# A change to a kernel

A Trainium2 kernel in Tile. Each change is traced through the code before it is run; then its result is given, and at the end why.

## The inputs

From the reference program:

~~~python
D_MODEL = 1024
BATCH = 1
SEQ = 512
DEPTH = 2
DEC_BATCH = 8
DEC_SEQ = 1
PAST_LEN = 4096
PAGE_SIZE = 128
N_META = 16
HEAD_DIM = 64
D_R = D_MODEL
N_HEADS = D_R // HEAD_DIM
D_C = D_MODEL
CONV_W = 3
LORA_W = 64
LORA_A = 64
LORA_G = 128
D_SHIFT = 3 * D_R + LORA_W + LORA_A + LORA_G
D_PROJ = D_SHIFT + 3 * D_C + 2 * D_MODEL
D_FF = 2816
RMS_EPS = 1e-6
GN_EPS = 64e-5
kernel_name = 'rwkv7_shortconv_macaron_hybrid_step'
_drawn_inputs = setup_inputs
def setup_inputs(seed: int = 0) -> dict:
    key = jax.random.key(seed)
    ks = jax.random.split(key, 28)
    def nrm(k, shape, s):
        return jax.random.normal(k, shape, jnp.float32) * s
    return {
        'x_prompt': nrm(ks[0], (BATCH, SEQ, D_MODEL), 1.0),
        'x_sample': nrm(ks[1], (DEC_BATCH, DEC_SEQ, D_MODEL), 1.0),
        'state_wkv': nrm(ks[2], (DEPTH, DEC_BATCH, N_HEADS, HEAD_DIM, HEAD_DIM), 0.3),
        'state_shift': nrm(ks[3], (DEPTH, DEC_BATCH, D_SHIFT), 1.0),
        'state_conv': nrm(ks[4], (DEPTH, DEC_BATCH, CONV_W - 1, D_C), 1.0),
        'meta_tokens': nrm(ks[5], (N_META, D_MODEL), 1.0),
        'norm_ffn1': 1.0 + nrm(ks[6], (DEPTH, D_MODEL), 0.02),
        'ffn1_w_in': nrm(ks[7], (DEPTH, D_MODEL, 2 * D_FF), D_MODEL ** -0.5),
        'ffn1_w_out': nrm(ks[8], (DEPTH, D_FF, D_MODEL), D_FF ** -0.5),
        'norm_mix': 1.0 + nrm(ks[9], (DEPTH, D_MODEL), 0.02),
        'w_in': nrm(ks[10], (DEPTH, D_MODEL, D_PROJ), D_MODEL ** -0.5),
        'mu_shift': jax.random.uniform(ks[11], (DEPTH, D_SHIFT), jnp.float32),
        'w0': jax.random.uniform(ks[12], (DEPTH, D_R), jnp.float32, minval=-4.0, maxval=1.0),
        'w_w2': nrm(ks[13], (DEPTH, LORA_W, D_R), 0.1 * LORA_W ** -0.5),
        'a0': nrm(ks[14], (DEPTH, D_R), 0.1),
        'w_a2': nrm(ks[15], (DEPTH, LORA_A, D_R), 0.5 * LORA_A ** -0.5),
        'w_g2': nrm(ks[16], (DEPTH, LORA_G, D_R), LORA_G ** -0.5),
        'k_k': 0.85 + nrm(ks[17], (DEPTH, D_R), 0.02),
        'k_a': 1.0 + nrm(ks[18], (DEPTH, D_R), 0.02),
        'r_k': nrm(ks[19], (DEPTH, N_HEADS, HEAD_DIM), 0.1),
        'lnx_w': 1.0 + nrm(ks[20], (DEPTH, D_R), 0.02),
        'lnx_b': nrm(ks[21], (DEPTH, D_R), 0.02),
        'conv_w': nrm(ks[22], (DEPTH, CONV_W, D_C), CONV_W ** -0.5),
        'w_o': nrm(ks[23], (DEPTH, D_MODEL, D_MODEL), D_MODEL ** -0.5),
        'norm_ffn2': 1.0 + nrm(ks[24], (DEPTH, D_MODEL), 0.02),
        'ffn2_w_in': nrm(ks[25], (DEPTH, D_MODEL, 2 * D_FF), D_MODEL ** -0.5),
        'ffn2_w_out': nrm(ks[26], (DEPTH, D_FF, D_MODEL), D_FF ** -0.5),
        'norm_final': 1.0 + nrm(ks[27], (D_MODEL,), 0.02),
    }
def setup_inputs(seed=0):
    import zlib
    import numpy as np
    out = dict(_drawn_inputs(seed))
    spreads = {}
    factors = {'norm_ffn1': 3.418,
     'w_w2': 6.672,
     'k_k': 84.484,
     'lnx_w': 27.487,
     'lnx_b': 27.08,
     'norm_ffn2': 5.359,
     'norm_final': 30.072,
     'r_k': 4.176}
    for name, (base, spread) in spreads.items():
        noise = np.random.default_rng([zlib.crc32(name.encode()), seed]).standard_normal(out[name].shape)
        drawn = base * np.exp(spread * noise) if base else spread * noise
        out[name] = __import__('jax').numpy.asarray(drawn.astype(out[name].dtype))
    for name, factor in factors.items():
        out[name] = (out[name] * factor).astype(out[name].dtype)
    return out
~~~

## The kernel

This version passes the check below. Parts that the changes do not touch are left out, as marked.

~~~python
from contextlib import ExitStack
import concourse.bass as bass
import concourse.tile as tile
from concourse import mybir
F32 = mybir.dt.float32
F32R = mybir.dt.float32r
AF = mybir.ActivationFunctionType
ALU = mybir.AluOpType
AX = mybir.AxisListType
PSUM = bass.MemoryType.PSUM
DRAM = bass.MemoryType.DRAM
P = 128
DEPTH = 2
NMETA = 16
SEQ = 512
L = NMETA + SEQ
NB = 8
NT = L + NB
H2 = NT // 2
KD = 8
FFT = 22
GROUPS = [(0, 8), (8, 8), (16, 6)]
C = 48
NC = L // C
D = 64
QW = 2 * C + D
MW = QW + 2 * C
NMV = 3
RW = C + D
NH = 16
INV_V = ()
FSCHED = [1, 1, 1, 1, 0, 1, 1, 1, 1]
RMS_EPS = 1e-6
GN_EPS = 64e-5
CDEC = 0.6065306597126334
_PC = {}
_o = 0
for _n, _w in (("g1", 8), ("gm", 8), ("g2", 8), ("mu", 26), ("w0", 8), ("a0", 8), ("kk", 8), ("ka", 8),
               ("rk", 8), ("lnw", 8), ("lnb", 8), ("cw", 24)):
    _PC[_n] = (_o, _w)
    _o += _w
NPAR = _o
def v2(ap):
    return ap.rearrange("p (a b) -> p a b", a=2)
def c3(ap):
    return ap.rearrange("p (c t) -> p c t", c=NC)
class Build:
    def __init__(self, ctx, tc, io):
        self.ctx, self.tc, self.nc, self.io = ctx, tc, tc.nc, io
    def consts(self):
        nc, tc = self.nc, self.tc
        cp = self.cp = self.ctx.enter_context(tc.tile_pool(name="cp", bufs=1))
        self.wp = self.ctx.enter_context(tc.tile_pool(name="wp", bufs=2))
        self.dp = self.ctx.enter_context(tc.tile_pool(name="dp", bufs=1, space=DRAM))
        cc = self.io["consts"]
        self.cst = {}
        off = 0
        for n, w in CONSTS:
            t = cp.tile([P, w], F32, name="c_" + n)
            nc.sync.dma_start(out=t, in_=cc[:, off:off + w])
            self.cst[n] = t
            off += w
        self.par = []
        for l in range(DEPTH):
            t = cp.tile([P, NPAR], F32, name=f"par{l}")
            nc.sync.dma_start(out=t, in_=self.io["params"][l])
            self.par.append(t)
        self.gfin = cp.tile([P, KD], F32, name="gfin")
        nc.sync.dma_start(out=self.gfin, in_=self.io["gfin"])
        self.bias = {}
        for n, v in (("eps", RMS_EPS), ("neps", -0.5 * RMS_EPS), ("gneps", GN_EPS)):
            t = cp.tile([P, 1], F32, name="b_" + n)
            nc.vector.memset(t, v)
            self.bias[n] = t
        self.R = cp.tile([P, NT], F32, name="R")
        self.XD = self.dp.tile([P, KD, NT], F32, name="XD")
    def pcol(self, l, n, i):
        o, w = _PC[n]
        return self.par[l][:, o + i:o + i + 1]
    def load_split(self, src, n, lo_eng=None):
        nc, wp = self.nc, self.wp
        rt = wp.tile([P, 1024], F32, tag="raw", name="raw")
        raw = rt[:, :n]
        nc.sync.dma_start(out=raw, in_=src)
        hi = wp.tile([P, 1024], F32R, tag="hi", name="hi")
        nc.scalar.activation(out=hi[:, :n], in_=raw, func=AF.Copy)
        lo = wp.tile([P, 1024], F32R, tag="lo", name="lo")
        (lo_eng or nc.vector).tensor_tensor(out=lo[:, :n], in0=raw, in1=hi[:, :n].bitcast(F32), op=ALU.subtract)
        return hi, lo
    def mm3(self, acc, hi, lo, ah, al, nk, c0=0):
        nc = self.nc
        for k in range(nk):
            w = slice((c0 + k) * P, (c0 + k + 1) * P)
            for i, (a, b) in enumerate(((hi, ah), (hi, al), (lo, ah))):
                for s in range(2):
                    nc.tensor.matmul(out=acc[:, s, :H2], lhsT=a[:, w], rhs=b[:, k, s * H2:(s + 1) * H2],
                                     start=(k == 0 and i == 0), stop=(k == nk - 1 and i == 2))
    def rms_rstd(self, pool, psp, X, out):
        nc = self.nc
        acc = None
        for k in range(KD):
            sq = pool.tile([P, NT], F32, tag="t1", name="sq")
            nc.scalar.activation(out=sq, in_=X[:, k, :], func=AF.Square)
            if acc is None:
                acc = sq
            else:
                a2 = pool.tile([P, NT], F32, tag="q", name="sqa")
                nc.gpsimd.tensor_tensor(out=a2, in0=acc, in1=sq, op=ALU.add)
                acc = a2
        ss = psp.tile([P, 2, 512], F32, tag="ps", name="ss")
        for s in range(2):
            nc.tensor.matmul(out=ss[:, s, :H2], lhsT=self.cst["ones"], rhs=acc[:, s * H2:(s + 1) * H2],
                             start=True, stop=True)
        rt = pool.tile([P, NT], F32, tag="sg", name="rt")
        nc.scalar.activation(out=v2(rt), in_=ss[:, :, :H2], func=AF.Sqrt, scale=1.0 / 1024, bias=self.bias["eps"])
        mh = pool.tile([P, NT], F32, tag="q2", name="mh")
        nc.scalar.activation(out=v2(mh), in_=ss[:, :, :H2], func=AF.Identity, scale=-0.5 / 1024,
                             bias=self.bias["neps"])
        r0 = pool.tile([P, NT], F32, tag="h", name="r0")
        nc.vector.reciprocal(out=r0, in_=rt)
        ra = pool.tile([P, NT], F32, tag="sg", name="ra")
        nc.vector.tensor_tensor(out=ra, in0=r0, in1=r0, op=ALU.mult)
        rb = pool.tile([P, NT], F32, tag="q2", name="rb")
        nc.vector.tensor_tensor(out=rb, in0=ra, in1=mh, op=ALU.mult)
        nc.vector.scalar_tensor_tensor(out=out, in0=rb, scalar=1.5, in1=r0, op0=ALU.add, op1=ALU.mult)
    def prep(self, pool, psp, X, l, gname):
        nc = self.nc
        xh = self.act.tile([P, KD, NT], F32R, tag="xh", name="xh")
        xl = self.act.tile([P, KD, NT], F32R, tag="xl", name="xl")
        for k in range(KD):
            g = self.pcol(l, gname, k)
            nc.scalar.activation(out=xh[:, k, :], in_=X[:, k, :], func=AF.Copy, scale=g)
            nc.vector.scalar_tensor_tensor(out=xl[:, k, :], in0=X[:, k, :], scalar=g, in1=xh[:, k, :].bitcast(F32),
                                           op0=ALU.mult, op1=ALU.subtract)
        self.rms_rstd(pool, psp, X, self.R)
        return xh, xl
    def ffn(self, sp, psp, X, w1, w2, l, gname):
        nc = self.nc
        xh, xl = self.prep(sp, psp, X, l, gname)
        R = self.R
        hs = {}
        def ffin(gi):
            f0, nf = GROUPS[gi]
            hh = sp.tile([P, 8, NT], F32R, tag="hh", name="hh")
            hl = sp.tile([P, 8, NT], F32R, tag="hl", name="hl")
            for j in range(nf):
                whi, wlo = self.load_split(w1[f0 + j, 0], 1024)
                ag = psp.tile([P, 2, 512], F32, tag="ps", name="ag")
                self.mm3(ag, whi, wlo, xh, xl, KD)
                t1 = sp.tile([P, NT], F32, tag="t1", name="t1")
                nc.vector.tensor_tensor(out=v2(t1), in0=ag[:, :, :H2], in1=v2(R), op=ALU.mult)
                sg = sp.tile([P, NT], F32, tag="sg", name="sg")
                nc.scalar.activation(out=sg, in_=t1, func=AF.Sigmoid)
                q = sp.tile([P, NT], F32, tag="q", name="q")
                nc.gpsimd.tensor_tensor(out=q, in0=t1, in1=sg, op=ALU.mult)
                q2 = sp.tile([P, NT], F32, tag="q2", name="q2")
                nc.gpsimd.tensor_tensor(out=q2, in0=q, in1=R, op=ALU.mult)
                whi, wlo = self.load_split(w1[f0 + j, 1], 1024)
                au = psp.tile([P, 2, 512], F32, tag="ps", name="au")
                self.mm3(au, whi, wlo, xh, xl, KD)
                h = sp.tile([P, NT], F32, tag="h", name="h")
                nc.vector.tensor_tensor(out=v2(h), in0=au[:, :, :H2], in1=v2(q2), op=ALU.mult)
                nc.scalar.activation(out=hh[:, j, :], in_=h, func=AF.Copy)
                nc.vector.tensor_tensor(out=hl[:, j, :], in0=h, in1=hh[:, j, :].bitcast(F32), op=ALU.subtract)
            hs[gi] = (hh, hl)
        def ffout(gi):
            f0, nf = GROUPS[gi]
            hh, hl = hs.pop(gi)
            for m in range(KD):
                whi, wlo = self.load_split(w2[m, :, f0 * P:(f0 + nf) * P], nf * P)
                a = psp.tile([P, 2, 512], F32, tag="ps", name="a")
                self.mm3(a, whi, wlo, hh, hl, nf)
                nc.vector.scalar_tensor_tensor(out=v2(X[:, m, :]), in0=a[:, :, :H2], scalar=0.5, in1=v2(X[:, m, :]),
                                               op0=ALU.mult, op1=ALU.add)
        ffin(0)
        ffin(1)
# ... lines 177 to 180 left out
    def mixer(self, l, xh, xl, mD, mS):
        tc, nc, io, cst, R = self.tc, self.nc, self.io, self.cst, self.R
        V, G, A, T, S = nc.vector, nc.gpsimd, nc.scalar, nc.tensor, nc.sync
        pc = lambda n, i: self.pcol(l, n, i)
        with ExitStack() as ctx:
            pp = ctx.enter_context(tc.tile_pool(name=f"mx{l}", bufs=1))
            psp = ctx.enter_context(tc.tile_pool(name=f"mps{l}", bufs=2, space=PSUM))
            dd = ctx.enter_context(tc.tile_pool(name=f"mdr{l}", bufs=2, space=DRAM))
            def tmp(name, n=544, bufs=7):
                return pp.tile([P, n], F32, tag="tA", name=name, bufs=bufs)
            def tmf(name, n=544):
                return pp.tile([P, n], F32, tag="tF", name=name, bufs=4)
            def tmg(name, n=L):
                return pp.tile([P, n], F32, tag="tG", name=name, bufs=1)
            omu = pp.tile([P, 26], F32, name="omu")
            o, _ = _PC["mu"]
            V.tensor_scalar(out=omu, in0=self.par[l][:, o:o + 26], scalar1=-1.0, scalar2=1.0, op0=ALU.mult, op1=ALU.add)
            nkk = pp.tile([P, 8], F32, name="nkk")
            o, _ = _PC["kk"]
            V.tensor_scalar(out=nkk, in0=self.par[l][:, o:o + 8], scalar1=-1.0, scalar2=None, op0=ALU.mult)
            oka = pp.tile([P, 8], F32, name="oka")
            o, _ = _PC["ka"]
            V.tensor_scalar(out=oka, in0=self.par[l][:, o:o + 8], scalar1=-1.0, scalar2=1.0, op0=ALU.mult, op1=ALU.add)
            def prow(n, w=8):
                o, _ = _PC[n]
                return self.par[l][:, o:o + w]
            sst = pp.tile([P, 2, NB], F32, name="sst")
            S.dma_start(out=sst, in_=io["sshift"][l][:, 24:])
            scv = tmp("scv")[:, :KD * 2 * NB].rearrange("p (a j b) -> p a j b", a=KD, j=2)
            S.dma_start(out=scv, in_=io["sconv"][l])
            NS = pp.tile([P, 26, 1 + NB], F32, name="NS")
            cs0 = pp.tile([P, KD, NB], F32, name="cs0")
# ... lines 213 to 218 left out
            CVP = pp.tile([P, KD, 2], F32, name="CVP")
            CVS = pp.tile([P, KD, 2, NB], F32, name="CVS")
            G.tensor_copy(out=CVS[:, :, 0, :], in_=scv[:, :, 1, :])
            SGA = pp.tile([P, 2, KD, NB], F32, name="SGA")
            GSs = pp.tile([P, KD, NB], F32, name="GSs")
            MBs = pp.tile([P, KD, NB], F32, name="MBs")
            mvs = []
            for i in range(NMV):
                mv = pp.tile([P, 6, MW], F32, name=f"mv{i}")
                G.tensor_copy(out=mv[:, :, 2 * C:QW], in_=cst["id2"].unsqueeze(1).to_broadcast([P, 6, D]))
                mvs.append(mv)
            BK = pp.tile([P, NC, 2 * C], F32, name="BK")
# ... lines 231 to 233 left out
            for i in range(2):
                t = pp.tile([P, NC, 2 * C], F32, name=f"Yd{i}")
                G.memset(t, 0.0)
                yds.append(t)
            def mname(c):
                return "mask" if c % 2 == 0 else "mask2"
            def mvc(mv, c):
                o = (c % 2) * 2 * C
                return mv[:, c // 2, o:o + QW]
            def order(c):
                return (0, C, 2 * C) if c % 2 == 0 else (D + C, D, 0)
            def proj(i):
                hi, lo = self.load_split(io["w_in"][l, i], 1024)
                acc = psp.tile([P, 2, 512], F32, tag="ps", name="acc")
                self.mm3(acc, hi, lo, xh, xl, KD)
                return acc
            def shift(i, acc, out, sample=None, dup=False):
                ps = tmp("ps_")
                V.memset(ps[:, 0:1], 0.0)
# ... lines 253 to 266 left out
            def split_act(src, name):
                h = pp.tile([P, 1, NT], F32R, name=name + "h")
                lo = pp.tile([P, 1, NT], F32R, name=name + "l")
                A.activation(out=h[:, 0, :], in_=src, func=AF.Copy)
                V.tensor_tensor(out=lo[:, 0, :], in0=src, in1=h[:, 0, :].bitcast(F32), op=ALU.subtract)
                return h, lo
# ... lines 273 to 283 left out
            SPL = [(0, 6), (6, 11)]
            PCS = [(0, 2, 4), (1, 3, 5), (6, 8, 10), (7, 9)]
            def stage_k(p):
# ... lines 287 to 289 left out
                acc = psp.tile([P, 2, 512], F32, tag="ps", name="acc")
# ... lines 291 to 293 left out
                acc = psp.tile([P, 2, 512], F32, tag="ps", name="acc")
# ... lines 295 to 305 left out
                pe = s["pe"] = pp.tile([P, NC], F32, tag="pe", name="pe", bufs=NMV)
                G.tensor_copy(out=pe.unsqueeze(2), in_=pm[:, :, C:C + 1])
                def chunks(t, o, par):
                    n = 6 - par
                    return t[:, 0:n, o:o + C]
                def halves(ap, par):
                    return ap[:, par::2, :]
                ip = tmp("ip")
# ... lines 314 to 319 left out
                for c0, c1 in SPL:
                    w = psp.tile([P, 512], F32, tag="wk", name="wn")
# ... lines 322 to 340 left out
                GT = c3(tmp("GT")[:, :L])
                GR = pp.tile([P, NC * RW + 16], F32, tag="GR", name="GR", bufs=NMV)
# ... lines 343 to 345 left out
                for cs in PCS:
                    n = len(cs)
                    w = psp.tile([P, 512], F32, tag="wk", name="wg")
# ... lines 349 to 357 left out
                td = dd.tile([2, NC, C, C], F32, tag="td", name="td")
                for h in range(2):
                    S.dma_start(out=td[h].rearrange("c s t -> s c t"), in_=GT[h * C:(h + 1) * C, :, :])
                HC = C // 2
                Ta = pp.tile([P, HC, C], F32, name="Ta")
                Tb = pp.tile([P, HC, HC], F32, name="Tb")
# ... lines 364 to 367 left out
                NP = 88
                X = pp.tile([P, C // 4, C], F32, name="Xinv")
                pr = pp.tile([P, 176], F32, name="pr")
                E = V if p in INV_V else G
# ... lines 372 to 379 left out
                xd = dd.tile([2, NC, C, C], F32, tag="xd", name="xd")
# ... lines 381 to 388 left out
                kt = s["kt"] = pp.tile([P, L], F32, tag="kt", name="kt", bufs=2)
                G.tensor_tensor(out=kt, in0=kh[:, :L], in1=ip[:, :L], op=ALU.mult)
                rk = s["rk"] = pp.tile([P, L], F32, tag="rk", name="rk", bufs=2)
                G.tensor_tensor(out=rk, in0=r[:, :L], in1=kh[:, :L], op=ALU.mult)
            def stage_v(p):
# ... lines 394 to 398 left out
                v = pp.tile([P, NC, 2, C], F32, name="v")
                shift(16 + p, proj(16 + p), v, dup=True)
                P1 = pp.tile([P, NC, QW], F32, tag="P1", name="P1", bufs=2)
                s["P1"] = P1
                for cs in PCS:
                    n = len(cs)
                    w = psp.tile([P, 512], F32, tag="wk", name="wv")
                    for i, c in enumerate(cs):
                        T.transpose(w[:2 * C, i * P:(i + 1) * P], v[:, c].rearrange("p a t -> p (a t)"), cst["id"])
                    Vd = pp.tile([P, 3, P], F32, tag="Vd", name="Vd", bufs=2)
                    V.tensor_tensor(out=Vd[:2 * C, :n, :], in0=w[:2 * C, :n * P].rearrange("p (c q) -> p c q", c=n),
                                    in1=cst["mv"][:2 * C].unsqueeze(1).to_broadcast([2 * C, n, P]), op=ALU.mult)
                    w = psp.tile([P, 512], F32, tag="wk", name="wg")
                    for i, c in enumerate(cs):
                        T.matmul(out=w[:2 * C, i * QW:(i + 1) * QW], lhsT=BK[:, c, :], rhs=mvc(mv, c), start=True, stop=True)
                    G2 = pp.tile([P, 3, QW], F32, tag="G2", name="G2", bufs=1)
                    mk = cst[mname(cs[0])][:2 * C].unsqueeze(1).to_broadcast([2 * C, n, QW])
                    V.tensor_tensor(out=G2[:2 * C, :n, :], in0=w[:2 * C, :n * QW].rearrange("p (c q) -> p c q", c=n), in1=mk, op=ALU.mult)
                    w = psp.tile([P, 512], F32, tag="wk", name="wp")
# ... lines 418 to 423 left out
                bv = pp.tile([P, L], F32, tag="bv", name="bv", bufs=2)
                for c0, c1 in SPL:
                    w = psp.tile([P, 512], F32, tag="wk", name="wb")
# ... lines 427 to 430 left out
            def chain(p):
# ... lines 432 to 435 left out
                for c in range(NC):
                    o1, o2, o3 = order(c)
                    cq = psp.tile([P, 512], F32, tag=tg, name="cq", bufs=1)
                    rh = pp.tile([P, 2, C], F32, tag="rh", name="rh", bufs=2)
# ... lines 440 to 449 left out
                    rd = pp.tile([P, P], F32, tag="rd", name="rd", bufs=2)
                    V.tensor_tensor(out=rd[:2 * C], in0=ct[:2 * C, 0:P], in1=cst["mv"][:2 * C], op=ALU.mult)
                    T.matmul(out=ct[:2 * C, P:2 * P], lhsT=Yd[:2 * C, c, :], rhs=rd[:2 * C], **gc)
                    ud = pp.tile([P, P], F32, tag="ud", name="ud", bufs=2)
# ... lines 454 to 456 left out
                    sx = pp.tile([P, 2, D], F32, tag="sx", name="sx", bufs=2)
# ... lines 458 to 461 left out
                    sd = pp.tile([P, P], F32, tag="sd" + tg, name="sd", bufs=2)
# ... lines 463 to 465 left out
            def gnorm(p):
# ... lines 467 to 469 left out
                for par in range(2):
                    n, o = 6 - par, order(par)[1]
                    w = psp.tile([P, 512], F32, tag=f"c{p % 2}", name="wm", bufs=1)
                    T.matmul(out=w[:, :n * C], lhsT=cst["cen"], rhs=P1[:, par::2, o:o + C], start=True, stop=True)
                    A.activation(out=c3(yc)[:, par::2, :], in_=w[:, :n * C].rearrange("p (c t) -> p c t", c=n), func=AF.Copy)
                for c0, c1 in SPL:
                    n, ts = (c1 - c0) * C, slice(c0 * C, c1 * C)
                    sq = pp.tile([P, 6 * C], F32, tag="tH", name="sq", bufs=1)
                    A.activation(out=sq[:, :n], in_=yc[:, ts], func=AF.Square)
                    w = psp.tile([P, 512], F32, tag=f"c{p % 2}", name="wm", bufs=1)
# ... lines 480 to 485 left out
            def stage_f(p):
                s = pers[p]
                acc = proj(34 + p)
                gc = tmf("gc")
                V.tensor_tensor(out=v2(gc[:, :NT]), in0=acc[:, :, :H2], in1=v2(R), op=ALU.mult)
                acc = proj(42 + p)
                hc = tmf("hc")
                V.tensor_tensor(out=v2(hc[:, :NT]), in0=acc[:, :, :H2], in1=v2(R), op=ALU.mult)
                u = tmf("u")
                V.memset(u[:, 0:2], 0.0)
                G.tensor_tensor(out=u[:, 2:2 + NT], in0=gc[:, :NT], in1=hc[:, :NT], op=ALU.mult)
                G.tensor_copy(out=CVP[:, p, :], in_=u[:, L:L + 2])
                G.tensor_copy(out=CVS[:, p, 1, :], in_=u[:, 2 + L:2 + NT])
                z = tmf("z")
                A.activation(out=z[:, :NT], in_=u[:, 2:2 + NT], func=AF.Copy, scale=pc("cw", 16 + p))
                V.scalar_tensor_tensor(out=z[:, :L], in0=u[:, 1:1 + L], scalar=pc("cw", 8 + p), in1=z[:, :L], op0=ALU.mult, op1=ALU.add)
                V.scalar_tensor_tensor(out=z[:, :L], in0=u[:, 0:L], scalar=pc("cw", p), in1=z[:, :L], op0=ALU.mult, op1=ALU.add)
                G.tensor_tensor(out=z[:, L:NT], in0=z[:, L:NT], in1=cs0[:, p, :], op=ALU.add)
                acc = proj(26 + p)
                gb = tmf("gb")
                V.tensor_tensor(out=v2(gb[:, :NT]), in0=acc[:, :, :H2], in1=v2(R), op=ALU.mult)
                G.tensor_tensor(out=z[:, :NT], in0=z[:, :NT], in1=gb[:, :NT], op=ALU.mult)
                acc = proj(58 + p)
                tb = tmf("tb")
                V.tensor_tensor(out=v2(tb[:, :NT]), in0=acc[:, :, :H2], in1=v2(R), op=ALU.mult)
                A.activation(out=tb[:, :NT], in_=tb[:, :NT], func=AF.Sigmoid)
                mb = s["mb"] = pp.tile([P, NT], F32, tag="mb", name="mb", bufs=1)
                G.tensor_tensor(out=mb[:, :NT], in0=z[:, :NT], in1=tb[:, :NT], op=ALU.mult)
                acc = proj(50 + p)
                ta = tmf("ta")
                V.tensor_tensor(out=v2(ta[:, :NT]), in0=acc[:, :, :H2], in1=v2(R), op=ALU.mult)
                A.activation(out=ta[:, :NT], in_=ta[:, :NT], func=AF.Sigmoid)
                hi, lo = self.load_split(io["w_lora"][l, p][:, 256:384], 128)
                acc = psp.tile([P, 2, 512], F32, tag="ps", name="acc")
                self.mm3(acc, hi, lo, lgh, lgl, 1)
                gs = s["gs"] = pp.tile([P, NT], F32, tag="gs", name="gs", bufs=1)
                V.tensor_tensor(out=v2(gs[:, :NT]), in0=acc[:, :, :H2], in1=v2(ta[:, :NT]), op=ALU.mult)
                G.tensor_copy(out=GSs[:, p, :], in_=gs[:, L:NT])
                G.tensor_copy(out=MBs[:, p, :], in_=mb[:, L:NT])
            def stage_m(p):
                s = pers.pop(p)
                mb, gs = s["mb"], s["gs"]
                V.scalar_tensor_tensor(out=gs[:, :L], in0=s["ya"], scalar=pc("lnb", p), in1=gs[:, :L], op0=ALU.add, op1=ALU.mult)
                G.tensor_tensor(out=mb[:, :L], in0=mb[:, :L], in1=gs[:, :L], op=ALU.add)
                S.dma_start(out=mD[p], in_=mb[:, :L])
            def sample():
                sm = [tmp("sm0"), tmp("sm1")]
                used = [0]
                def t8(name):
                    i, j = divmod(used[0], 8)
                    used[0] += 1
                    return sm[i][:, j * 64:(j + 1) * 64].rearrange("p (a b) -> p a b", a=KD)
                V6 = tmp("V6")[:, :KD * 6 * NB].rearrange("p (a i b) -> p a i b", a=KD, i=6)
                w_, kh_, v_, na_, bb_, r_ = (V6[:, :, i, :] for i in range(6))
                sst = tmp("sst")[:, :24 * NB].rearrange("p (a b) -> p a b", a=24)
                S.dma_start(out=sst, in_=io["sshift"][l][:, :24])
                omu8 = lambda t0: b8(omu[:, t0:t0 + 8])
                mu8 = lambda t0: b8(prow("mu", 26)[:, t0:t0 + 8])
                t, k = t8("t"), t8("k")
                for t0, dst in ((0, r_), (8, k), (16, v_)):
                    G.tensor_tensor(out=dst, in0=NS[:, t0:t0 + 8, 1:], in1=omu8(t0), op=ALU.mult)
                    G.tensor_tensor(out=t, in0=sst[:, t0:t0 + 8, :], in1=mu8(t0), op=ALU.mult)
                    G.tensor_tensor(out=dst, in0=dst, in1=t, op=ALU.add)
                sg_, a_ = SGA[:, 0], SGA[:, 1]
                A.activation(out=w_, in_=sg_, func=AF.Exp, scale=-CDEC)
                kf = t8("kf")
                G.tensor_tensor(out=kf, in0=a_, in1=b8(prow("ka")), op=ALU.mult)
                G.tensor_tensor(out=kf, in0=kf, in1=b8(oka), op=ALU.add)
                G.tensor_tensor(out=kh_, in0=k, in1=kf, op=ALU.mult)
                G.tensor_tensor(out=na_, in0=k, in1=b8(nkk), op=ALU.mult)
                kq = t8("kq")
                A.activation(out=kq, in_=na_, func=AF.Square)
                w = psp.tile([P, 512], F32, tag="wk", name="ws")
                T.matmul(out=w[:, :64], lhsT=cst["bo"], rhs=kq.rearrange("p a b -> p (a b)"), start=True, stop=True)
                rn = t8("rn")
                rnf = rn.rearrange("p a b -> p (a b)")
                V.tensor_scalar(out=rnf, in0=w[:, :64], scalar1=1e-24, scalar2=None, op0=ALU.max)
                V.reciprocal(out=rnf, in_=rnf)
                G.tensor_tensor(out=rn, in0=rn, in1=a_, op=ALU.mult)
                V.scalar_tensor_tensor(out=bb_, in0=na_, scalar=-1.0, in1=rn, op0=ALU.mult, op1=ALU.mult)
# ... lines 566 to 568 left out
                w = psp.tile([P, 512], F32, tag="wk", name="ws")
                T.matmul(out=w[:, :64], lhsT=cst["bo"], rhs=bn.rearrange("p a b -> p (a b)"), start=True, stop=True)
                V.tensor_tensor(out=bn, in0=w[:, :64].rearrange("p (a b) -> p a b", a=KD), in1=v_, op=ALU.mult)
                vd = dd.tile([6 * NB, KD * P], F32, tag="vd", name="vd", bufs=1)
                for q in range(2):
                    w = psp.tile([P, 512], F32, tag="wk", name="ws")
                    for i in range(4):
                        T.transpose(w[:48, i * P:(i + 1) * P], V6[:, q * 4 + i].rearrange("p a b -> p (a b)"), cst["id"])
                    vt = tmf("vt")[:, :512]
                    V.tensor_copy(out=vt[:48], in_=w[:48])
                    S.dma_start(out=vd[:, q * 512:(q + 1) * 512], in_=vt[:48])
                VB = tmp("VB")[:, :6 * D].rearrange("p (i d) -> p i d", i=6)
                for i in range(6):
                    S.dma_start(out=VB[:, i, :], in_=vd[i * NB:(i + 1) * NB].rearrange("b (h d) -> (b h) d", d=D))
                SV = 8
                y, sa = sm[1][:, 384:448], sm[1][:, 448:512]
                bv_ = lambda i: VB[:, i, :].unsqueeze(1).to_broadcast([P, SV, D])
                for q in range(D // SV):
                    vs = slice(q * SV, (q + 1) * SV)
                    stf = tmf("st")[:, :SV * D]
                    st = stf.rearrange("p (a b) -> p a b", a=SV)
                    S.dma_start(out=stf, in_=io["swkv"][l][:, q * SV * D:(q + 1) * SV * D])
                    t1 = tmf("t1")[:, :SV * D].rearrange("p (a b) -> p a b", a=SV)
                    G.tensor_tensor(out=t1, in0=st, in1=bv_(3), op=ALU.mult)
                    V.tensor_reduce(out=sa[:, vs], in_=t1, op=ALU.add, axis=AX.X)
                    G.tensor_tensor(out=st, in0=st, in1=bv_(0), op=ALU.mult)
                    t2 = tmf("t2")[:, :SV * D].rearrange("p (a b) -> p a b", a=SV)
                    G.tensor_tensor(out=t2, in0=bv_(4), in1=sa[:, vs].unsqueeze(2).to_broadcast([P, SV, D]), op=ALU.mult)
                    G.tensor_tensor(out=st, in0=st, in1=t2, op=ALU.add)
                    t3 = tmf("t3")[:, :SV * D].rearrange("p (a b) -> p a b", a=SV)
                    G.tensor_tensor(out=t3, in0=bv_(1), in1=VB[:, 2, vs].unsqueeze(2).to_broadcast([P, SV, D]), op=ALU.mult)
                    G.tensor_tensor(out=st, in0=st, in1=t3, op=ALU.add)
                    S.dma_start(out=io["o_sswkv"][l][:, q * SV * D:(q + 1) * SV * D], in_=stf)
                    t4 = tmf("t4")[:, :SV * D].rearrange("p (a b) -> p a b", a=SV)
                    G.tensor_tensor(out=t4, in0=st, in1=bv_(5), op=ALU.mult)
                    V.tensor_reduce(out=y[:, vs], in_=t4, op=ALU.add, axis=AX.X)
                yd = dd.tile([NB, KD * P], F32, tag="yd", name="yd", bufs=1)
                S.dma_start(out=yd.rearrange("b (h d) -> (b h) d", d=D), in_=y)
                w = psp.tile([P, 512], F32, tag="wk", name="ws")
                for q in range(2):
                    yb = tmf("yb")
                    S.dma_start(out=yb[:NB, :512], in_=yd[:, q * 512:(q + 1) * 512])
                    for i in range(4):
                        j = q * 4 + i
                        T.transpose(w[:, j * NB:(j + 1) * NB], yb[:NB, i * P:(i + 1) * P], cst["id"][:NB, :NB])
                ys = t8("ys")
                f = lambda ap: ap.rearrange("p a b -> p (a b)")
                V.tensor_copy(out=f(ys), in_=w[:, :64])
                w = psp.tile([P, 512], F32, tag="wk", name="ws")
                T.matmul(out=w[:, :64], lhsT=cst["cen"], rhs=f(ys), start=True, stop=True)
                A.activation(out=f(ys), in_=w[:, :64], func=AF.Copy)
                sq = t8("sq")
                A.activation(out=f(sq), in_=f(ys), func=AF.Square)
                w = psp.tile([P, 512], F32, tag="wk", name="ws")
                T.matmul(out=w[:, :64], lhsT=cst["bo64"], rhs=f(sq), start=True, stop=True)
                A.activation(out=f(sq), in_=w[:, :64], func=AF.Ln, bias=self.bias["gneps"])
                A.activation(out=f(sq), in_=f(sq), func=AF.Exp, scale=-0.5)
                V.tensor_tensor(out=ys, in0=ys, in1=sq, op=ALU.mult)
                V.tensor_tensor(out=ys, in0=ys, in1=b8(prow("lnw")), op=ALU.mult)
                V.tensor_tensor(out=ys, in0=ys, in1=bn, op=ALU.add)
                V.tensor_tensor(out=ys, in0=ys, in1=b8(prow("lnb")), op=ALU.add)
                return ys
            def sample_m(ys):
                V.tensor_tensor(out=ys, in0=ys, in1=GSs, op=ALU.mult)
                V.tensor_tensor(out=ys, in0=ys, in1=MBs, op=ALU.add)
                S.dma_start(out=mS, in_=ys)
                S.dma_start(out=io["o_shift"][l], in_=NS)
                S.dma_start(out=io["o_convp"][l], in_=CVP)
                S.dma_start(out=io["o_convs"][l], in_=CVS)
            fdone = 0
            mdone = 0
            stage_k(0)
            for p in range(KD + 1):
                if p >= 1:
                    chain(p - 1)
                    gnorm(p - 1)
                for j in range(FSCHED[p] + 1):
                    while mdone < min(p, fdone):
                        stage_m(mdone)
                        mdone += 1
                    if j == 0:
                        if p + 1 < KD:
                            stage_k(p + 1)
                        if p < KD:
                            stage_v(p)
                        if p == KD - 1:
                            ys = sample()
                    if j < FSCHED[p]:
                        stage_f(fdone)
                        fdone += 1
            sample_m(ys)
    def wo(self, l, X, psp, pool, mD, mS):
        nc = self.nc
        mh = self.act.tile([P, KD, NT], F32R, tag="xh", name="mh")
        ml = self.act.tile([P, KD, NT], F32R, tag="xl", name="ml")
        for p in range(KD):
            m = pool.tile([P, NT], F32, tag="t1", name="m")
            nc.sync.dma_start(out=m[:, :L], in_=mD[p])
            nc.sync.dma_start(out=m[:, L:], in_=mS[:, p, :])
            nc.scalar.activation(out=mh[:, p, :], in_=m, func=AF.Copy)
            nc.vector.tensor_tensor(out=ml[:, p, :], in0=m, in1=mh[:, p, :].bitcast(F32), op=ALU.subtract)
        for j in range(KD):
            nc.sync.dma_start(out=X[:, j, :], in_=self.XD[:, j, :])
            hi, lo = self.load_split(self.io["w_o"][l, j], 1024)
            a = psp.tile([P, 2, 512], F32, tag="ps", name="a")
            self.mm3(a, hi, lo, mh, ml, KD)
            nc.vector.tensor_tensor(out=v2(X[:, j, :]), in0=a[:, :, :H2], in1=v2(X[:, j, :]), op=ALU.add)
    def build(self):
        tc, nc, io = self.tc, self.nc, self.io
        self.consts()
        self.act = self.ctx.enter_context(tc.tile_pool(name="act", bufs=1))
        mD = [self.dp.tile([KD, P, L], F32, name=f"mD{l}") for l in range(DEPTH)]
        mS = [self.dp.tile([P, KD, NB], F32, name=f"mS{l}") for l in range(DEPTH)]
        for l in range(DEPTH + 1):
            with ExitStack() as ctx:
                sp = ctx.enter_context(tc.tile_pool(name=f"ff{l}", bufs=2))
                psp = ctx.enter_context(tc.tile_pool(name=f"fps{l}", bufs=3, space=PSUM))
                X = sp.tile([P, KD, NT], F32, name="X", bufs=1)
                if l == 0:
                    for k in range(KD):
                        nc.sync.dma_start(out=X[:, k, :], in_=io["x"][:, k, :])
                else:
                    self.wo(l - 1, X, psp, sp, mD[l - 1], mS[l - 1])
                    self.ffn(sp, psp, X, io["f2_in"][l - 1], io["f2_out"][l - 1], l - 1, "g2")
                if l < DEPTH:
                    self.ffn(sp, psp, X, io["f1_in"][l], io["f1_out"][l], l, "g1")
                    xh, xl = self.prep(sp, psp, X, l, "gm")
                    for k in range(KD):
                        nc.sync.dma_start(out=self.XD[:, k, :], in_=X[:, k, :])
                else:
                    self.rms_rstd(sp, psp, X, self.R)
                    for k in range(KD):
                        t = sp.tile([P, NT], F32, tag="t1", name="yo")
                        nc.vector.scalar_tensor_tensor(out=t, in0=X[:, k, :], scalar=self.gfin[:, k:k + 1], in1=self.R,
                                                       op0=ALU.mult, op1=ALU.mult)
                        nc.sync.dma_start(out=io["o_y"][:, k, :], in_=t)
            if l < DEPTH:
                self.mixer(l, xh, xl, mD[l], mS[l])
CONSTS = [("id", 128), ("id2", 64), ("ones", 128), ("bo", 128), ("bo64", 128), ("cen", 128), ("mask", QW), ("mask2", QW), ("mv", 128),
          ("rst", L)]
def _consts():
    import numpy as np
    f = np.float32
    o = {}
    o["id"] = np.eye(P, dtype=f)
    o["id2"] = np.concatenate([np.eye(D, dtype=f)] * 2)
    o["ones"] = np.ones((P, P), f)
    hb = np.arange(P) // D
    o["bo"] = (hb[:, None] == hb[None]).astype(f)
    o["bo64"] = o["bo"] / f(D)
    o["cen"] = np.eye(P, dtype=f) - o["bo64"]
    m = np.ones((P, QW), f)
    s = np.arange(P) % C
    t = np.arange(C)
    m[:, :C] = t[None] > s[:, None]
    m[:, C:2 * C] = t[None] >= s[:, None]
    o["mask"] = m
    o["mask2"] = np.concatenate([m[:, 2 * C:], m[:, C:2 * C], m[:, :C]], axis=1)
    o["mv"] = ((np.arange(P) // C)[:, None] == hb[None]).astype(f)
    o["rst"] = np.broadcast_to((np.arange(L) % C != 0).astype(f), (P, L))
    return np.concatenate([o[n] for n, _ in CONSTS], axis=1)
def _xid():
    import numpy as np
    x = np.zeros((88, C // 4, C), np.float32)
    for p in range(88):
        for j in range(C // 4):
            x[p, j, 4 * j + p // 22] = 1
    return x.reshape(88, -1)
_OUTS = {
    "o_y": (P, KD, NT),
# ... lines 739 to 744 left out
def layout(i):
    import numpy as np
    c = np.ascontiguousarray
    fm = lambda a: c(a.T.reshape(-1, P, a.shape[0]).transpose(1, 0, 2))
    col = lambda a: a.reshape(DEPTH, -1, P).transpose(0, 2, 1)
    def wt(w, n):
        dd, k, m = w.shape
        return w.reshape(dd, k // P, P, m // P, P).transpose(0, 3, 2, 1, 4).reshape(dd, m // P, P, k)
    d = {}
    x = np.concatenate([i["meta_tokens"], i["x_prompt"][0], i["x_sample"][:, 0]], axis=0)
    d["x"] = fm(x)
    for n in ("1", "2"):
        w = wt(i[f"ffn{n}_w_in"], None)
        d[f"f{n}_in"] = c(w.reshape(DEPTH, 2, FFT, P, 1024).transpose(0, 2, 1, 3, 4))
        d[f"f{n}_out"] = c(wt(i[f"ffn{n}_w_out"], None))
    d["w_in"] = c(wt(i["w_in"], None))
    d["w_o"] = c(wt(i["w_o"], None))
    lw = i["w_w2"].reshape(DEPTH, 64, KD, P).transpose(0, 2, 1, 3)
    la = i["w_a2"].reshape(DEPTH, 64, KD, P).transpose(0, 2, 1, 3)
# ... lines 764 to 775 left out
    d["xid"] = _xid()
    return d
def unlayout(r):
    import numpy as np
    c = np.ascontiguousarray
    y = r["o_y"].transpose(2, 1, 0).reshape(NT, 1024)
# ... lines 782 to 784 left out
    sh = r["o_shift"]
    return (c(y[NMETA:L][None]), c(y[L:][:, None]), c(sp),
            c(sh[:, :, :, 0].transpose(0, 2, 1).reshape(DEPTH, 1, -1)),
            c(r["o_convp"].transpose(0, 3, 2, 1).reshape(DEPTH, 1, 2, 1024)),
# ... lines 789 to 791 left out
def kernel(**inputs):
    import numpy as np
    import concourse.bacc as bacc
    from concourse.bass_utils import run_bass_kernel_spmd
    nc = bacc.Bacc("TRN2", target_bir_lowering=False, num_devices=1)
    arrays, io = {}, {}
    for n, a in layout({k: np.asarray(v) for k, v in inputs.items()}).items():
        arrays["in_" + n] = a
        io[n] = nc.dram_tensor("in_" + n, a.shape, mybir.dt.from_np(a.dtype), kind="ExternalInput").ap()
    for n, s in _OUTS.items():
        io[n] = nc.dram_tensor("out_" + n, s, F32, kind="ExternalOutput").ap()
    with tile.TileContext(nc) as tc:
        with ExitStack() as ctx:
            Build(ctx, tc, io).build()
    r = run_bass_kernel_spmd(nc, [arrays], core_ids=[0])
    return unlayout({n: np.asarray(r.results[0]["out_" + n]) for n in _OUTS})
~~~

## The check

Each version is built for the chip and then run in the instruction-level simulator with its race detector on. The run must end, and the outputs must be finite and agree with the reference within bounds. A version can fail by a data race, a semaphore race, a deadlock, NaN or inf, wrong values, a read of memory that it has not written, or a refusal by the build. The simulator fills memory that was never written with NaN and refuses most reads of bytes that still belong to an earlier tile. Tile gives a tile its slot at its first write; tiles of one tag take their slots in the order in which the code first writes them, while other ready work may be reordered; a deadlock over slots is found when the kernel is built. The race detector takes semaphore waits and drains, with what follows from them, as order. Queue order serves between TensorE's matmuls and transposes, except in the row-tile case below; on another engine it does not order a compute instruction's write after an earlier compute instruction's read, whatever the distance. It also counts as data races, when nothing orders them, two engines on one PSUM bank and 32-partition quadrant, reads included; two matmuls from different row tiles of one tiling mode into one bank and quadrant; and two Pool instructions in which different Q7 cores both read or both write the same 16 partitions, the cores being counted from each operand's start partition. A wait on an engine's compute instruction covers its earlier compute instructions. Most reads of SBUF or PSUM bytes last written under another tensor's name are refused, padding included.

## Change 1, to the kernel above

~~~diff
--- before.py
+++ after.py
@@ -1,3 +1,4 @@
+import heapq
 from contextlib import ExitStack
 import concourse.bass as bass
 import concourse.tile as tile
@@ -40,13 +41,184 @@
     _PC[_n] = (_o, _w)
     _o += _w
 NPAR = _o
+TABLES = {AF.Exp: 0, AF.Tanh: 0, AF.Sigmoid: 2, AF.Sqrt: 3, AF.Ln: 5}
+ENGINES = ("tensor", "vector", "scalar", "gpsimd", "sync")
+class Op:
+    __slots__ = ("seq", "eng", "fn", "args", "kw", "cost", "lat", "npred", "succ", "ready", "prio", "tiles", "first",
+                 "tab")
+class Slots:
+    def __init__(self, bufs, gate):
+        self.bufs, self.gate, self.line, self.held, self.waiting = bufs, gate, [], {}, []
+class Life:
+    def __init__(self, slots, opener):
+        self.slots, self.opener, self.left, self.fin = slots, opener, 0, 0.0
+class Engine:
+    def __init__(self, sched, name):
+        self.sched, self.name = sched, name
+    def __getattr__(self, fn):
+        return lambda *a, **k: self.sched.add(self.name, fn, a, k)
+class Sched:
+    HOP = 0.2
+    DMA_FIXED = 1.8
+    DMA_RATE = 3.6e5
+    def __init__(self, tc):
+        self.nc = tc.nc
+        for e in ENGINES:
+            setattr(self, e, Engine(self, e))
+        self.ops, self.acc, self.free, self.slots, self.life = [], {}, {}, {}, {}
+        self.table, self.end, self.boost = None, 0.0, 0
+    @staticmethod
+    def box(ap):
+        t = ap.tensor
+        dims = [tuple(x) for x in ap.ap]
+        if t.space == DRAM:
+            return 0, 1, ap.offset, ap.offset + sum((n - 1) * s for s, n in dims) + 1
+        w = 1
+        for n in t.shape[1:]:
+            w *= n
+        p, f = divmod(ap.offset, w)
+        return p, p + dims[0][1], f, f + sum((n - 1) * s for s, n in dims[1:]) + 1
+    @staticmethod
+    def width(ap):
+        n = 1
+        for x in ap.shape[1:]:
+            n *= x
+        return n
+    def price(self, eng, fn, out, ins, kw):
+        n = self.width(out)
+        if fn == "dma_start":
+            return 0.48, self.DMA_FIXED + 4 * n * out.shape[0] / self.DMA_RATE
+        if eng == "tensor":
+            if fn == "transpose" or kw.get("is_transpose"):
+                return n / 1200, self.HOP
+            return n / 2400 * (1 if ins[0].dtype == F32R else 4), self.HOP
+        if eng == "vector":
+            if fn == "reciprocal":
+                return 0.12 + n * 6.16e-3, self.HOP
+            if fn == "tensor_reduce":
+                n = self.width(ins[0])
+            return (0.13 if len(ins) > 2 else 0.07) + n / 960, self.HOP
+        if eng == "scalar":
+            psum = any(x.tensor.space == PSUM for x in ins + [out])
+            return (0.05 if psum else 0.095) + (0.09 if "scale" in kw else 0) + n / 1200, self.HOP
+        return 0.15 + n * 2.1e-3, self.HOP
+    def add(self, eng, fn, args, kw):
+        o = Op()
+        o.seq, o.eng, o.fn, o.args, o.kw = len(self.ops), eng, fn, args, kw
+        out = kw["out"] if "out" in kw else args[0]
+        ins = [x for x in list(args) + list(kw.values()) if hasattr(x, "tensor") and x is not out]
+        o.cost, o.lat = self.price(eng, fn, out, ins, kw)
+        o.tab = TABLES.get(kw.get("func")) if eng == "scalar" else None
+        o.succ, o.ready, o.prio, o.first, o.tiles, o.npred = [], 0.0, o.seq - self.boost, [], [], 0
+        preds = {}
+        for ap, wr in [(x, False) for x in ins] + [(out, True)]:
+            t = ap.tensor
+            if not hasattr(t, "tag_meta"):
+                continue
+            n = t.name
+            if n not in self.acc:
+                self.acc[n] = [], []
+                if t.space != DRAM:
+                    key = str(t.cap_key)
+                    if key not in self.slots:
+                        self.slots[key] = Slots(t.bufs or t.tag_meta.bufs, self.end)
+                    self.life[n] = Life(self.slots[key], o)
+                    self.slots[key].line.append(n)
+                    o.first.append(n)
+            if n not in o.tiles:
+                o.tiles.append(n)
+                if n in self.life:
+                    lf = self.life[n]
+                    lf.left += 1
+                    preds[id(lf.opener)] = lf.opener
+                    if n in lf.slots.held:
+                        lf.slots.held[n] = None
+            b = self.box(ap)
+            writes, reads = self.acc[n]
+            for c, q in writes + reads if wr else writes:
+                if c[0] < b[1] and b[0] < c[1] and c[2] < b[3] and b[2] < c[3]:
+                    preds[id(q)] = q
+            if wr:
+                for a in (writes, reads):
+                    a[:] = [x for x in a if not (b[0] <= x[0][0] and x[0][1] <= b[1] and b[2] <= x[0][2] and x[0][3] <= b[3])]
+                writes.append((b, o))
+            else:
+                reads.append((b, o))
+        for q in preds.values():
+            if q is o:
+                continue
+            if q.succ is None:
+                self.follow(q, o)
+            else:
+                q.succ.append(o)
+                o.npred += 1
+        self.ops.append(o)
+    @staticmethod
+    def follow(q, o):
+        o.ready = max(o.ready, q.ready + (0.0 if q.eng == o.eng and q.fn != "dma_start" else q.lat))
+    def offer(self, o):
+        for n in o.first:
+            s = self.life[n].slots
+            if s.line[0] != n or len(s.held) >= s.bufs and all(x is None for x in s.held.values()):
+                s.waiting.append(o)
+                return
+        first, o.first = o.first, []
+        for n in first:
+            s = self.life[n].slots
+            s.line.pop(0)
+            o.ready = max(o.ready, s.gate)
+            if len(s.held) >= s.bufs:
+                old = min((x for x in s.held if s.held[x] is not None), key=s.held.get)
+                o.ready = max(o.ready, s.held.pop(old))
+            s.held[n] = None
+        heapq.heappush(self.wait[o.eng], (o.ready, o.seq, o))
+        for n in first:
+            self.retry(self.life[n].slots)
+    def retry(self, s):
+        again, s.waiting = s.waiting, []
+        for o in again:
+            self.offer(o)
+    def flush(self):
+        self.wait = {e: [] for e in ENGINES}
+        avail = {e: [] for e in ENGINES}
+        for o in self.ops:
+            if o.npred == 0:
+                self.offer(o)
+        for _ in range(len(self.ops)):
+            t, e = min((max(self.free.get(e, 0.0), 0.0 if avail[e] else self.wait[e][0][0]), e)
+                       for e in ENGINES if avail[e] or self.wait[e])
+            while self.wait[e] and self.wait[e][0][0] <= t:
+                o = heapq.heappop(self.wait[e])[2]
+                heapq.heappush(avail[e], (o.prio, o.seq, o))
+            o = heapq.heappop(avail[e])[2]
+            c = o.cost
+            if o.tab is not None and o.tab != self.table:
+                c, self.table = c + 1.28, o.tab
+            self.free[e] = o.ready = t + c
+            self.end = max(self.end, o.ready)
+            getattr(getattr(self.nc, e), o.fn)(*o.args, **o.kw)
+            succ, o.succ = o.succ, None
+            for q in succ:
+                self.follow(o, q)
+                q.npred -= 1
+                if q.npred == 0:
+                    self.offer(q)
+            for n in o.tiles:
+                if n in self.life:
+                    lf = self.life[n]
+                    lf.left -= 1
+                    lf.fin = max(lf.fin, o.ready + o.lat)
+                    if lf.left == 0:
+                        lf.slots.held[n] = lf.fin
+                        self.retry(lf.slots)
+        self.ops = []
 def v2(ap):
     return ap.rearrange("p (a b) -> p a b", a=2)
 def c3(ap):
     return ap.rearrange("p (c t) -> p c t", c=NC)
 class Build:
     def __init__(self, ctx, tc, io):
-        self.ctx, self.tc, self.nc, self.io = ctx, tc, tc.nc, io
+        self.ctx, self.tc, self.nc, self.io = ctx, tc, Sched(tc), io
     def consts(self):
         nc, tc = self.nc, self.tc
         cp = self.cp = self.ctx.enter_context(tc.tile_pool(name="cp", bufs=1))
@@ -657,6 +829,7 @@
                         stage_f(fdone)
                         fdone += 1
             sample_m(ys)
+            nc.flush()
     def wo(self, l, X, psp, pool, mD, mS):
         nc = self.nc
         mh = self.act.tile([P, KD, NT], F32R, tag="xh", name="mh")
@@ -675,6 +848,7 @@
             nc.vector.tensor_tensor(out=v2(X[:, j, :]), in0=a[:, :, :H2], in1=v2(X[:, j, :]), op=ALU.add)
     def build(self):
         tc, nc, io = self.tc, self.nc, self.io
+        self.ctx.enter_context(tc.manual_schedule())
         self.consts()
         self.act = self.ctx.enter_context(tc.tile_pool(name="act", bufs=1))
         mD = [self.dp.tile([KD, P, L], F32, name=f"mD{l}") for l in range(DEPTH)]
@@ -702,6 +876,7 @@
                         nc.vector.scalar_tensor_tensor(out=t, in0=X[:, k, :], scalar=self.gfin[:, k:k + 1], in1=self.R,
                                                        op0=ALU.mult, op1=ALU.mult)
                         nc.sync.dma_start(out=io["o_y"][:, k, :], in_=t)
+                nc.flush()
             if l < DEPTH:
                 self.mixer(l, xh, xl, mD[l], mS[l])
 CONSTS = [("id", 128), ("id2", 64), ("ones", 128), ("bo", 128), ("bo64", 128), ("cen", 128), ("mask", QW), ("mask2", QW), ("mv", 128),
~~~

### Trace

**Step 1. The diff in order.**
- `import heapq` and `TABLES`, `ENGINES`, `Op`, `Slots`, `Life`, `Engine`, `Sched`: host-side Python that records calls and replays them in another order. They add no tile, bank, tag or shape.
- `self.nc` becomes `Sched(tc)`. Every `nc.sync`, `nc.vector`, `nc.scalar`, `nc.gpsimd` and `nc.tensor` call is recorded.
- `nc.flush()` comes after `sample_m(ys)` in `mixer`, and after the `if`/`else` in `build`.
- `tc.manual_schedule()` is entered before `consts()`.

The instruction set and operands stay the same. The order in which Tile sees them changes.

**Step 2. Is anything recorded but emitted after its pool closes, or never?** The first `nc.flush()` in `build` sits at 16 columns, inside `with ExitStack() as ctx:`, so `sp` and `psp` are still open. The one in `mixer` is at the level of `sample_m(ys)`, inside that function's `with`. Ops from `consts()` wait in `self.ops` until the l=0 flush, and their pools belong to `self.ctx`. For l=2 the flush follows the `o_y` stores and no mixer runs. There are five flushes: ff0, mx0, ff1, mx1, ff2. Nothing is left over.

**Step 3. Are all operands found?** `out = kw["out"] if "out" in kw else args[0]` covers `memset(t, v)` and `T.transpose(w[...], in, id)`. `ins` scans args and keyword values, so `scalar=g`, `scale=g`, `bias=...` and `lhsT` count as reads. An in-place call such as `V.reciprocal(out=rnf, in_=rnf)` drops the input by `x is not out`, but the write is compared with `writes + reads`, which includes the earlier writer. Kernel I/O tensors have no `tag_meta` and are skipped. Inputs are only read, and the printed output stores hit disjoint ranges: `o_sswkv` by `q`, `o_y` by `k`. That holds.

**Step 4. Can `box` miss an overlap?** For SBUF, `w` is the row width. For `ag[:, :, :H2]`, shape [128,2,512], offset 0: p 0..128, f 0 to 512+263+1 = 776. For `acc[:, 1, :H2]`: f 512..776. These overlap. `P1[:, par::2, o:o+C]` gets its bounding range. A zero broadcast step adds nothing. The `bitcast(F32)` from F32R keeps the element size. For DRAM, `XD[:, k, :]` becomes offset k·544 plus a span over all partitions, so distinct k falsely overlap. This only adds edges, always from an earlier op to a later one.

A write deletes contained older entries. Each deleted one was just made a predecessor of that write, so a later op is ordered through the write. No printed access pattern escapes its box.

**Step 5. Replay order.** An op is offered when `npred == 0`, and `o.succ = None` marks it issued. If `q.succ is None` in a later segment, only the time is carried over, correctly because q was already emitted. Sequence numbers restart after `self.ops = []`, but the heaps are rebuilt, so ties on `(ready, seq, o)` never compare `Op`. Tile therefore receives producers before consumers and still generates the waits itself for the new order. Same-engine overlaps and PSUM bank sharing by two engines are its task on whatever sequence it gets.

**Step 6. Slots of SBUF and PSUM tags.** Take `tag="t1"` in `ff0`, bufs 2. The first access of `sq` k=0 appends to `line`, and k=1 and k=2 follow. k=0 and k=1 open; k=2 needs `held` to contain a finished entry. `sq` 0 has `left` 2 (Square, and the gpsimd add of k=1); when both are issued, `held[n] = fin` and `retry` lets k=2 in. A middle trip behaves the same with ffn's `t1`. Last, in ff2, the `yo` tiles open after earlier `t1` tiles release. Thus an older tile has had its last accessor emitted before a slot is taken again.

**Step 7. Could the replay itself stall (`min` of an empty sequence)?** A head-of-line tile takes only a slot that is its own next one, so opening early steals nothing from another tag's earlier tile. Data edges point backwards in code order. The slot demands are those the kernel already met under the same first-write rule. No cycle is created in the printed lines.

**Step 8. Tiles that live across segments.** `xh` of "gm" is written in ff0 and read in mx0. After ff0 its `left` is 0 and `held` has a time. When the mixer ops are added, `lf.slots.held[n] = None` marks it live again, before any eviction could occur, since the next `xh` (`mh`) is first written in ff1. The `cst` and `par` tiles and `R` are sole tiles of their tags. Nothing is evicted under a later reader.

**Step 9. Does moving TensorE work within a bank break accumulation?** The Trainium skill's PSUM page says a start matmul clears written-bits over the whole bank of the quadrants it writes. In `mm3`, s=0 and s=1 are in different 2 KiB banks, and repeated writes to one half share a box, so `start` at k=0, i=0 stays first. `wg` and `wv` use closed single-shot groups in disjoint columns, where order does not matter. In `chain`, `ct[:2 * C, P:2 * P]` uses `**gc`, whose content is left out. `preds[id(lf.opener)] = lf.opener` keeps a tile's first matmul ahead of all others, and the `rd` operand ties the second group behind the first. A chain with further start flags in hidden lines cannot be judged.

**Step 10. DRAM tiles.** `if t.space != DRAM:` leaves `td` and `xd` (bufs=2, eight each per layer) out of `Slots`. Could `td` of p+2 be written before the last access of `td` p? Within one `td`, its store and load are ordered by box. Across p, nothing explicit orders them. `td` p+2 needs `GT`, whose `tA` line opens in code order, after the projections and Pool work of two more stages. `heapq.heappush(avail[e], (o.prio, o.seq, o))` prefers lower sequence numbers on every engine, so an older load that is ready goes first. A load of p can be held by the single-buffer `Ta`/`Tb`, but that inversion's Pool work also precedes later stages by priority. Overtaking by two whole stages is possible in principle and looks remote. The printed lines do not show it. `vd` and `yd` occur once per layer.

**Step 11. New order and other rules.** No operand changes engine, so legality and space are unaltered. Tile-name uniqueness and `cap_key` are builder matters not decided by the print.

**Step 12. Weighing.** No certain fault appears. The riskiest access is same-bank matmul order in `chain`, closed as far as printed by the opener edge. The forecast is that the version passes.

Verdict before the run: it passes the check (chance of passing: 73 in 100).

### Result

The version passed the check.

## Why change 1 passed

A near version deadlocked:

~~~text
DeadlockException: Deadlock detected!
Tile acc_4253 (needed by I-5913, InstMatmult from kernel.py::198) is waiting for a slot of tag 'ps' of pool 'mps0' (bufs=2); all of that tag's slots are held by acc_4241, acc_4243.
Tile raw_4296 (needed by I-6001, InstDMACopy from kernel.py::198) is waiting for a slot of tag 'raw' (without tag= or offset=, a tile's tag is its name) of pool 'wp' (bufs=2); all of that tag's slots are held by raw_4262, raw_4284.
If the tiles on a line above must be live at the same time, raise bufs= for their tag or give some of them another tag.
  line 977, in kernel: with tile.TileContext(nc) as tc:
~~~

From that version to this one:

~~~diff
--- before.py
+++ after.py
@@ -51,6 +51,6 @@
         self.bufs, self.gate, self.line, self.held, self.waiting = bufs, gate, [], {}, []
 class Life:
-    def __init__(self, slots):
-        self.slots, self.left, self.fin = slots, 0, 0.0
+    def __init__(self, slots, opener):
+        self.slots, self.opener, self.left, self.fin = slots, opener, 0, 0.0
 class Engine:
     def __init__(self, sched, name):
@@ -123,5 +123,5 @@
                     if key not in self.slots:
                         self.slots[key] = Slots(t.bufs or t.tag_meta.bufs, self.end)
-                    self.life[n] = Life(self.slots[key])
+                    self.life[n] = Life(self.slots[key], o)
                     self.slots[key].line.append(n)
                     o.first.append(n)
@@ -131,4 +131,5 @@
                     lf = self.life[n]
                     lf.left += 1
+                    preds[id(lf.opener)] = lf.opener
                     if n in lf.slots.held:
                         lf.slots.held[n] = None
~~~

`offer` checks slots only for the op that first names a tile (`for n in o.first`). That op must therefore also be the tile's first write in the emitted order, because Tile gives the slot at the first write.

`mm3` shows how this can break. For k=0, i=0 the s=0 matmul opens `acc`; the s=1 matmul writes the other half, so its box does not overlap the opener's. In the near version nothing tied s=1 to the opener. While the opener sat in `s.waiting`, s=1 could be issued as soon as its operands were ready, and Tile then needed a slot that `Slots` had not granted.

The message fits: `acc_4253`, needed by an `InstMatmult`, waits for tag `ps` of `mps0`, whose two slots are held by `acc_4241` and `acc_4243`. Their remaining accessors were likely still to be emitted, behind that matmul. `raw_4296` is likely stuck as a consequence. Which matmul I-5913 is, the message does not say.

`preds[id(lf.opener)] = lf.opener` makes every other accessor of an SBUF or PSUM tile a successor of the opener, so none is emitted before the slot is granted. The per-tag order in which slots are granted comes from `s.line[0] != n`. The rule that the first write takes the slot is stated with the check; it decides here because `tc.manual_schedule()` holds each engine to the emitted order; the gap is in the code. The deadlock was found while building, so no program existed.

On a chip. No chip run of this version is shown, and a pass in the simulator leaves that open.

The trace in hindsight. The forecast was right. Steps 6 and 7 carried the slot question but looked only at opening ops and at the replay itself stalling; neither asked whether a non-opener could write first. Step 9 quoted the opener edge, yet for accumulation order.

Step 4's numbers are false: "512+263+1 = 776" and "512..776" should be 512+267+1 = 780 and 512..780, since `NT` is 536 and `H2` 268; "k·544" should be k·536. The overlap conclusions survive.

Step 9's `**gc` and step 10's `Ta`/`Tb` order rested on left-out lines, and step 10's "looks remote" was a guess. The pass shows no build deadlock or detected race over `td`/`xd` in this order.

To carry over. When a change reorders instructions and gates slots only on the op that first names a tile, check that every other accessor, including writers of a disjoint part such as the second half in `mm3`, depends on that op.
